# A change to a kernel

A Trainium2 kernel in Tile. Each change is traced through the code before it is run; then its result is given, and at the end why.

## The inputs

From the reference program:

~~~python
D_MODEL = 1024
BATCH = 1
SEQ = 512
DEPTH = 2
CHUNK = 64
N_MIXERS = 2
N_CONV_LAYERS = (DEPTH + 1) // 2
N_SSD_LAYERS = DEPTH // 2
N_MOD = 6
EPS = 1e-6
SC_WIDTH = 3
M_EXPAND = 2
M_D_INNER = M_EXPAND * D_MODEL
M_HEAD_DIM = 64
M_N_HEADS = M_D_INNER // M_HEAD_DIM
M_N_GROUPS = 8
M_HEADS_PER_GROUP = M_N_HEADS // M_N_GROUPS
M_D_STATE = 128
M_CONV_WIDTH = 4
M_CONV_DIM = M_D_INNER + 2 * M_N_GROUPS * M_D_STATE
M_IN_DIM = M_D_INNER + M_CONV_DIM + M_N_HEADS
SSD_CHUNK = CHUNK
D_FF = -(-8 * D_MODEL // (3 * 256)) * 256
DEPTH_2 = 1
HEAD_DIM = 64
A_HEADS = 8
A_KV_HEADS = 2
A_WINDOW = 128
B_HEADS = 8
B_KV_GROUPS = 2
CMP_BLOCK = 32
CMP_STRIDE = 16
CMP_HIDDEN = 256
SLC_BLOCK = 64
SLC_TOPK = 16
NSA_WINDOW = 512
NUM_BUCKETS = 32
MAX_DISTANCE = 128
D_FF_2 = 2816
CONV_WIDTH = 3
Q_BLOCK = 128
NEG = -1e30
BIG = 1e30
A_Q_DIM = A_HEADS * HEAD_DIM
A_KV_DIM = A_KV_HEADS * HEAD_DIM
B_Q_DIM = B_HEADS * HEAD_DIM
B_KV_DIM = B_KV_GROUPS * HEAD_DIM
def setup_inputs(seed=0):
    out = dict(first_inputs(seed))
    for name, value in second_inputs(seed + 1).items():
        if name != "x":
            out[name + "_2"] = value
    return out
def setup_inputs(seed=0):
    import zlib
    import numpy as np
    out = dict(_drawn_inputs(seed))
    spreads = {}
    factors = {'m_conv_b': 7.031,
     'm_d': 3.149,
     'm_norm_g': 8.0,
     'norm_mix_2': 8.0,
     'attn_sinks_2': 64.0,
     'cmp_pos_k_2': 8.0,
     'cmp_pos_v_2': 11.042,
     'norm_ffn_2': 4.268,
     'conv_b_2': 8.0}
    for name, (base, spread) in spreads.items():
        noise = np.random.default_rng([zlib.crc32(name.encode()), seed]).standard_normal(out[name].shape)
        drawn = base * np.exp(spread * noise) if base else spread * noise
        out[name] = __import__('jax').numpy.asarray(drawn.astype(out[name].dtype))
    for name, factor in factors.items():
        out[name] = (out[name] * factor).astype(out[name].dtype)
    return out
~~~

## The kernel

This version passes the check below. Parts that the changes do not touch are left out, as marked.

~~~python
import math
from contextlib import ExitStack
import numpy as np
import concourse.bass as bass
import concourse.tile as tile
from concourse import mybir
from concourse._compat import with_exitstack
from concourse.masks import make_identity
import concourse._compat as _compat
def _warn_once_fixed(msg, *args, **kwargs):
    pass
_compat.warn_once_per_call_stack = _warn_once_fixed
_compat.log.warn_once_per_call_stack = _warn_once_fixed
try:
    import concourse.bass as _b
    _b.log.warn_once_per_call_stack = _warn_once_fixed
except Exception:
    pass
F32 = mybir.dt.float32
F32R = mybir.dt.float32r
BF16 = mybir.dt.bfloat16
AF = mybir.ActivationFunctionType
OP = mybir.AluOpType
PSUM = bass.MemoryType.PSUM
EPS = 1e-6
D = 1024
T = 512
FF = 2816
KD = 8
KF = 22
def dram(ap, off, pat):
    return bass.AP(tensor=ap.tensor, offset=ap.offset + off, ap=pat)
class WeightStream:
    def __init__(self, nc, pool, raw_bufs, split_bufs):
        self.nc, self.pool = nc, pool
        self.rb, self.sb = raw_bufs, split_bufs
        self.items, self.subs = [], []
        self.loaded = self.split = self.used = 0
    def add(self, loads, shape, subs):
        self.items.append({"loads": loads, "shape": shape, "raw": None})
        for s in subs:
            self.subs.append((len(self.items) - 1, s))
    def add_in(self, w, cols, kd=KD, group=128):
        n = sum(c for _, c in cols)
        row = w.shape[-1]
        loads, o = [], 0
        for c0, c in cols:
            loads.append(((slice(None), slice(o, o + c)), dram(w, c0, [[row, 128], [128 * row, kd], [1, c]])))
            o += c
        subs = [(slice(None), slice(j, min(j + group, n))) for j in range(0, n, group)]
        self.add(loads, [kd, n], subs)
    def add_out(self, w, half, k0, nk):
        row = w.shape[-1]
        src = dram(w, k0 * 128 * row + half * 512, [[row, 128], [128 * row, nk], [1, 512]])
        subs = [(slice(j, min(j + 2, nk)), slice(None)) for j in range(0, nk, 2)]
        self.add([((slice(None), slice(None)), src)], [nk, 512], subs)
    def _load(self, upto):
        while self.loaded < min(upto + 1, len(self.items)):
            it = self.items[self.loaded]
            a, b = it["shape"]
            raw = self.pool.tile([128, 2048], F32, name="wraw", bufs=self.rb)
            it["raw"] = raw[:, :a * b].rearrange("p (a b) -> p a b", b=b)
            for (sa, sb), src in it["loads"]:
                self.nc.sync.dma_start(it["raw"][:, sa, sb], src)
            self.loaded += 1
    def _split(self, upto):
        while self.split < min(upto + 1, len(self.subs)):
            i, s = self.subs[self.split]
            self._load(i)
            raw = self.items[i]["raw"][:, s[0], s[1]]
            a, b = raw.shape[1], raw.shape[2]
            h = self.pool.tile([128, 1024], F32R, name="wh", bufs=self.sb)
            l = self.pool.tile([128, 1024], F32R, name="wl", bufs=self.sb)
            h = h[:, :a * b].rearrange("p (a b) -> p a b", b=b)
            l = l[:, :a * b].rearrange("p (a b) -> p a b", b=b)
            self.nc.scalar.activation(h, raw, AF.Copy)
            self.nc.vector.tensor_tensor(l, raw, h.bitcast(F32), OP.subtract)
            self.subs[self.split] = (i, (h, l))
            last = self.split + 1 == len(self.subs) or self.subs[self.split + 1][0] != i
            self.split += 1
            if last:
                self._load(i + self.rb)
    def prefetch(self, n):
        self._split(self.used + n - 1)
    def get(self, ahead=None):
        k = self.used
        self.used += 1
        self._split(k + (self.sb - 1 if ahead is None else ahead))
        return self.subs[k][1]
@with_exitstack
def kernel_body(ctx: ExitStack, tc: tile.TileContext, I, out, stop=None):
    nc = tc.nc
    pe, act, dve, pool, sync = nc.tensor, nc.scalar, nc.vector, nc.gpsimd, nc.sync
    const = ctx.enter_context(tc.tile_pool(name="const", bufs=1))
    wpool = ctx.enter_context(tc.tile_pool(name="wpool", bufs=3))
    keep = ctx.enter_context(tc.tile_pool(name="keep", bufs=1))
    phase = {}
    dpool = ctx.enter_context(tc.tile_pool(name="dpool", bufs=1, space=bass.MemoryType.DRAM))
    ctx.enter_context(tc.manual_schedule())
    ws = WeightStream(nc, wpool, 2, 4)
    def ps(name="ps"):
        return phase["psum"][1].tile([128, 512], F32, name=name, bufs=phase["banks"][name])
    def open_pool(key, name, **kw):
        st = ExitStack()
        phase[key] = (st, st.enter_context(tc.tile_pool(name=name, bufs=1, **kw)))
    def open_psum(name, **banks):
        if "psum" in phase:
            close_pool("psum")
        phase["banks"] = banks
        open_pool("psum", name, space=PSUM)
    def close_pool(key):
        phase.pop(key)[0].close()
    def work(shape, name, bufs=1, dt=F32):
        return phase["work"][1].tile(shape, dt, name=name, bufs=bufs)
    def hidden():
        return phase["hid"][1].tile([128, T], F32, name="hid", bufs=phase["nhid"])
    def tmp(name="t512", bufs=None, n=512, dt=F32):
        return work([128, n], name, bufs or phase.get("ntmp", 4), dt)
    def col(name="c1", bufs=8, n=1):
        return keep.tile([128, n], F32, name=name, bufs=bufs)
    open_psum("psum0", ps=5, py=2, pf=1)
    ident = const.tile([128, 128], F32, name="ident")
    make_identity(nc, ident)
    ones = const.tile([128, 128], F32, name="ones")
    nc.gpsimd.memset(ones, 1.0)
    def plan():
        def outw(w, nk):
            for half in range(2):
                for k in range(0, nk, 4):
                    ws.add_out(w, half, k, min(4, nk - k))
# ... lines 131 to 149 left out
        def cmp_w1(w, i):
            ws.add([((slice(None), slice(None)), dram(w, i * 512 * 256, [[256, 128], [128 * 256, 4], [1, 256]]))],
                   [4, 256], [(slice(None), slice(None))])
# ... lines 153 to 176 left out
    def columns(src, rows, name, where=const):
        dst = where.tile([128, rows], F32, name=name)
        parts = []
        for r0 in range(0, rows, 128):
            n = min(128, rows - r0)
            t = work([128, 128], "tcol", 9)
            pool.dma_start(t[:n], dram(src, r0 * 128, [[128, n], [1, 128]]))
            parts.append((r0, n, t))
        def rest():
            for r0, n, t in parts:
                p = ps()
                pe.transpose(p[:, :n], t[:n], ident[:n, :n])
                dve.tensor_copy(dst[:, r0:r0 + n], p[:, :n])
        return dst, rest
    open_pool("ada", "ada")
    open_pool("work", "w0")
    c_col = const.tile([128, 8], F32, name="c_col")
    t8 = work([8, 128], "t8")
    sync.dma_start(t8, dram(I["c"], 0, [[128, 8], [1, 128]]))
    p0 = ps()
    pe.transpose(p0[:, :8], t8, ident[:8, :8])
    act.activation(c_col, p0[:, :8], AF.Silu)
    mod = dpool.tile([24, 512], F32, name="mod")
    ada_ps = {}
    def ada_tile(shape, name, bufs):
        return phase["ada" if "ada" in phase else "work"][1].tile(shape, F32, name=name, bufs=bufs)
    def ada_load(n, s, bufs, queue):
        t = ada_tile([128, 2048], "big", bufs)
        queue.dma_start(t.rearrange("p (k c) -> p k c", k=2),
                        dram(I["ada_w"], 2 * s * 128 * 12288 + n * D, [[12288, 128], [128 * 12288, 2], [1, D]]))
        return t
    ada_in = {}
    def ada_begin(n):
        i, s, k = n // 6, (n // 3) % 2, n % 3
        b, g = ada_tile([128, 512], "yg", 4)[:64], None
        dve.memset(b, 0.0)
        for q in range(2):
            sync.dma_start(b[32 * q:32 * q + 1, :], dram(I["ada_b"], n * D + q * 512, [[512, 1], [1, 512]]))
        if k == 1:
            dve.tensor_scalar(b, b, 1.0, None, op0=OP.add)
        if k:
            g = ada_tile([128, 512], "yg", 4)[:64]
            dve.memset(g, 1.0)
            for q in range(2):
                sync.dma_start(g[32 * q:32 * q + 1, :], dram(I["norm_g"], (4 * i + 2 * s + k - 1) * D + q * 512, [[512, 1], [1, 512]]))
        ada_in[n] = b, g
    def ada_step(n, s, raw, tag="py"):
        if s == 0:
            ada_ps[n] = ps(tag)
            for q in range(2):
                pe.matmul(ada_ps[n][32 * q:32 * q + 32, :], ones[32 * q:32 * q + 1, :32], ada_in[n][0][32 * q:32 * q + 1, :],
                          start=True, stop=False, tile_position=(32 * q, 32 * q))
        for k in range(2):
            for q in range(2):
                z = 32 * (2 * k + q)
                pe.matmul(ada_ps[n][z:z + 32, :], c_col[:, 2 * s + k:2 * s + k + 1].to_broadcast([128, 32]),
                          raw[:, D * k + 512 * q:D * k + 512 * q + 512], start=(s == 0 and k == 1), stop=(s == 3),
                          tile_position=(0, z))
    def ada_end(n):
        g, p = ada_in.pop(n)[1], ada_ps.pop(n)
        o = ada_tile([128, 512], "yg", 4)[:64]
        act.activation(o, p[64:], AF.Copy)
        dve.tensor_tensor(o, o, p[:64], OP.add)
        if g is not None:
            dve.tensor_tensor(o, o, g, OP.mult)
        for q in range(2):
            sync.dma_start(mod[2 * n + q:2 * n + q + 1, :], o[32 * q:32 * q + 1, :])
        return o
    class Ada:
        def __init__(self, rows, bufs):
            self.todo = [(n, s) for n in rows for s in range(4)]
            self.bufs, self.ready = bufs, []
            ada_begin(rows[0])
            for _ in range(bufs):
                self.load()
        def load(self):
            n = len(self.ready)
            if n < len(self.todo):
                self.ready.append(ada_load(*self.todo[n], self.bufs, pool))
        def step(self):
            if self.todo:
                n, s = self.todo.pop(0)
                ada_step(n, s, self.ready.pop(0))
                self.load()
                if s == 3:
                    ada_end(n)
                    if self.todo:
                        ada_begin(n + 1)
    def row(name, n):
        t = work([128, D], name)
        pool.dma_start(t, dram(mod[0:1, 0:1], n * D, [[0, 128], [1, D]]))
        return t
    def bcast(name, src, off, n=D):
        t = work([128, n], name)
        pool.dma_start(t, dram(src, off, [[0, 128], [1, n]]))
        return t
    x = []
    saved = dpool.tile([T, D], F32, name="saved")
    def open_x(name, src):
        open_pool("x", name, side="right")
        x[:] = [phase["x"][1].tile([128, D + 1], F32, name=f"x{b}") for b in range(4)]
        for b in range(4):
            pool.memset(x[b][:, D:], 32.0 * math.sqrt(EPS))
            sync.dma_start(x[b][:, :D], dram(src, b * 128 * D, [[D, 128], [1, D]]))
    open_pool("early", "early", side="right")
    early = phase["early"][1]
    mhalf = const.tile([128, 8], F32, name="mhalf")
    pool.memset(mhalf, -0.5)
    def rsqrt(v, n=1):
        y = col(f"r{n}", 4, n)
        pool.tensor_tensor(y, v, mhalf[:, :n], OP.pow)
        return y
    def mean_square(src, n, name="ms"):
        m = col(name, 6)
        junk = work([128, D + 1], "junk", 1, BF16)
        act.activation(junk[:, :n], src, AF.Square, scale=1.0 / 32.0, accum_out=m)
        return m
    class Split:
        def __init__(self):
            self.h = [keep.tile([128, 4, T], F32R, name=f"xh{i}") for i in range(2)]
            self.l = [keep.tile([128, 4, T], F32R, name=f"xl{i}") for i in range(2)]
            self.first = []
        def H(self, kt):
            return self.h[kt // 4][:, kt % 4, :]
        def L(self, kt):
            return self.l[kt // 4][:, kt % 4, :]
    hx = {}
    def hrow(b):
        if "hrow" not in phase or b % 2 == 0:
            phase["hrow"] = ada_tile([128, 2 * D], "big", phase["nbig"])
        return phase["hrow"][:, b % 2 * D:b % 2 * D + D]
    def scale_rows(b, A):
        h = hx[b] = hrow(b)
        if len(A) == 1:
            dve.tensor_tensor(h, x[b][:, :D], A[0], OP.mult)
        else:
            for i in range(2):
                sl = slice(512 * i, 512 * i + 512)
                dve.tensor_tensor(h[:, sl], x[b][:, sl], A[i], OP.mult)
    def diagonal(r):
        d = work([128, 128], "diag", 2)
        dve.tensor_scalar(d, ident, r, None, op0=OP.mult)
        return d
    def turn(b, diag, B, X, tag):
        h = hx.pop(b)
        r = []
        for i in range(2):
            p = ps(tag)
            for k in range(4):
                kt = 4 * i + k
                o = p[:, k * 128:(k + 1) * 128]
                if B is not None:
                    lhsT, rhs = B(kt)
                    pe.matmul(o, lhsT, rhs, start=True, stop=False)
                pe.matmul(o, h[:, kt * 128:(kt + 1) * 128], diag, start=(B is None), stop=True)
            p3 = p.rearrange("p (k t) -> p k t", k=4)
            act.activation(X.h[i][:, :, b * 128:(b + 1) * 128], p3, AF.Copy)
            r.append(p3)
        return r
    def low(b, r, X):
        sl = slice(b * 128, (b + 1) * 128)
        for i in range(2):
            dve.tensor_tensor(X.l[i][:, :, sl], r[i], X.h[i][:, :, sl].bitcast(F32), OP.subtract)
    def shift_rows(n):
        t = work([8, 128], "shift")
        pool.dma_start(t, dram(mod[0:1, 0:1], n * D, [[128, 8], [1, 128]]))
        return lambda kt: (t, ident[:8, kt:kt + 1].to_broadcast([8, 128]))
    def gemm_in(X, w, p, n=128, nk=KD, o=0):
        wh, wl = w
        for kt in range(nk):
            a, b = wh[:, kt, o:o + n], wl[:, kt, o:o + n]
            pe.matmul(p[:n], a, X.H(kt), start=(kt == 0), stop=False)
            pe.matmul(p[:n], a, X.L(kt), start=False, stop=False)
            pe.matmul(p[:n], b, X.H(kt), start=False, stop=(kt == nk - 1))
        return p
    def gemm_half(X, w, p, n, half):
        wh, wl = w
        s = slice(256 * half, 256 * half + 256)
        for kt in range(KD):
            a, b = wh[:, kt, :n], wl[:, kt, :n]
            pe.matmul(p[:n, s], a, X.H(kt)[:, s], start=(kt == 0), stop=False)
            pe.matmul(p[:n, s], a, X.L(kt)[:, s], start=False, stop=False)
            pe.matmul(p[:n, s], b, X.H(kt)[:, s], start=False, stop=(kt == KD - 1))
    class First:
        def __init__(self, X, ns):
            self.X, self.ns, self.w, self.p = X, ns, [], []
        def begin(self, upto):
            while len(self.w) < min(upto, len(self.ns)):
                i = len(self.w)
                self.w.append(ws.get(len(self.ns) - 1 - i))
                self.p.append(ps())
                gemm_half(self.X, self.w[i], self.p[i], self.ns[i], 0)
        def end(self):
            for i, n in enumerate(self.ns):
                gemm_half(self.X, self.w[i], self.p[i], n, 1)
                if i < len(self.ns) - 1:
                    ws.prefetch(i + 1)
            self.X.first = list(zip(self.p, self.ns))
    def gx(X, n=128, tag="ps"):
        if X.first:
            p, m = X.first.pop(0)
            assert m == n
            return p
        return gemm_in(X, ws.get(), ps(tag), n=n)
    TAIL = 4
    class OutHalf:
        def __init__(self, hid, nk, half, bufs=5):
            self.hid, self.nk, self.half, self.bufs = hid, nk, half, bufs
            self.banks = None
            self.tail = TAIL if half else 2
            self.parts, self.W, self.k = {}, {}, 0
        def split(self, k):
            if k < self.nk and k not in self.parts:
                h = work([128, T], "hh", self.bufs, F32R)
                l = work([128, T], "hl", self.bufs, F32R)
                act.activation(h, self.hid[k], AF.Copy)
                dve.tensor_tensor(l, self.hid[k], h.bitcast(F32), OP.subtract)
                self.parts[k] = (h, l)
        def mm(self, k, b):
            if self.banks is None:
                self.banks = [ps(t) for t in (("py", "py", "pf", "ps") if self.half else ("ps",) * 4)]
            h, l = self.parts[k]
            wh, wl = self.W[k]
            s = slice(b * 128, (b + 1) * 128)
            pe.matmul(self.banks[b], h[:, s], wh, start=(k == 0), stop=False)
            pe.matmul(self.banks[b], h[:, s], wl, start=False, stop=False)
            pe.matmul(self.banks[b], l[:, s], wh, start=False, stop=(k == self.nk - 1))
        def weights(self, k):
            if k % 2 == 0:
                w = ws.get(2 if self.half and k > self.nk - self.tail else None)
                for j in range(2):
                    self.W[k + j] = (w[0][:, j, :], w[1][:, j, :])
        def early(self, upto, last=6):
            k = self.k
            while k < upto:
                self.split(k)
                if k + 1 < last:
                    self.split(k + 1)
                self.weights(k)
                for b in range(4):
                    self.mm(k, b)
                k += 1
            self.k = k
# ... lines 420 to 430 left out
                for k in range(nk - self.tail, nk):
                    self.mm(k, b)
                done(b, self.banks[b])
    def sublayer_out(hid, nk, G, A, B, first=None, gain=None, save=False, begun=None):
        yg, ss, t, r1, ms, dg, tp = {}, {}, {}, {}, {}, {}, {}
        X = Split() if first else None
        F = First(X, first) if first else None
        def half_done(b, bank):
            if gain is not None:
                xb = x[b][:, :512]
                dve.scalar_tensor_tensor(xb, bank, gain, xb, op0=OP.mult, op1=OP.add)
                return
            m = mean_square(bank, 512)
            ss[b] = col("ss", 4)
            pool.tensor_scalar(ss[b], m, EPS, None, op0=OP.add)
            yg[b] = work([128, 512], "yg", 4)
            dve.tensor_tensor(yg[b], bank, G[:, :512], OP.mult)
        def stats(b, bank):
            if gain is not None:
                t[b] = bank
                return
            m = mean_square(bank, 512)
            t[b] = tmp()
            dve.tensor_tensor(t[b], bank, G[:, 512:], OP.mult)
            v = col("v1", 4)
            pool.tensor_tensor(v, m, ss[b], OP.add)
            r1[b] = rsqrt(v)
        def update(b):
            lo, hi = x[b][:, :512], x[b][:, 512:D]
            if gain is None:
                dve.scalar_tensor_tensor(lo, yg[b], r1[b], lo, op0=OP.mult, op1=OP.add)
            dve.scalar_tensor_tensor(hi, t[b], gain if gain is not None else r1[b], hi, op0=OP.mult, op1=OP.add)
            if save:
                pool.dma_start(saved[b * 128:(b + 1) * 128, :], x[b][:, :D])
            ms[b] = mean_square(x[b], D + 1)
        def normed(b):
            ms[b] = rsqrt(ms[b])
            if first:
                scale_rows(b, [A])
        def tail_done(b, bank):
            if not first:
                stats(b, bank)
                update(b)
# ... lines 474 to 489 left out
            if b == 3:
# ... lines 491 to 493 left out
                finish_first(X, F, B, dg, tp, lambda: dg.__setitem__(3, diagonal(ms[3])))
        (begun or OutHalf(hid, nk, 0)).run(half_done)
        OutHalf(hid, nk, 1).run(tail_done)
        return X
    def finish_first(X, F, B, dg, tp, last_diag):
        if 1 not in tp:
            tp[1] = turn(1, dg[1], B, X, "ps")
            low(1, tp[1], X)
        F.begin(2)
        tp[2] = turn(2, dg[2], B, X, "py")
        low(2, tp[2], X)
        last_diag()
        F.begin(4)
        tp[3] = turn(3, dg[3], B, X, "py")
        low(3, tp[3], X)
        F.end()
    def conv(src, taps, bias):
        y = tmp()
        n = len(taps)
        act.activation(y, src, AF.Identity, bias=bias, scale=taps[-1])
        for d in range(1, n):
            dve.scalar_tensor_tensor(y[:, d:], src[:, :T - d], taps[n - 1 - d], y[:, d:], op0=OP.mult, op1=OP.add)
        return y
# ... lines 517 to 531 left out
                hid.append(h)
        return hid
    def swiglu(X, fill=None):
        hid = []
        for j in range(0, KF, 2):
            g = []
            for _ in range(2):
                p = gx(X)
                t = tmp()
                act.activation(t, p, AF.Silu)
                g.append(t)
            if fill and j:
                fill()
            for i, t in enumerate(g):
                p = gx(X)
                if fill and j > 2:
                    fill()
                h = hidden()
                dve.tensor_tensor(h, t, p, OP.mult)
                hid.append(h)
        return hid
    def ssd(X):
        wp = phase["work"][1]
        G, R, P = 8, 4, 64
        upper = work([128, 128], "upper")
        pool.memset(upper, 1.0)
        pool.affine_select(upper, upper, pattern=[[1, 128]], compare_op=OP.is_ge, fill=0.0, base=0,
                           channel_multiplier=-1)
        brow = work([128, 32], "brow")
        arow = work([128, 32], "arow")
        drow = work([128, 32], "drow")
# ... lines 563 to 573 left out
        S = [128, 4, 32]
        v, u, s, s2, q, dt = (work([128, 128], n) for n in ("dv", "du", "dte", "ds", "dq", "dt"))
        cs, dte, dec, csT = u, s, s2, dtT
        csd = dpool.tile([32, T], F32, name="csd")
        def b3(r):
            return r[:, None, :].to_broadcast(S)
        def r3(t):
            return t.rearrange("p (c h) -> p c h", c=4)
# ... lines 582 to 600 left out
        def sum_step():
            pc = ps()
            pe.matmul(pc[:, :128], upper, v, start=True, stop=True)
            pe.matmul(pc[:, 128:256], ones, v, start=True, stop=True)
            dve.tensor_copy(cs, pc[:, :128])
            dve.tensor_tensor(dte, pc[:, 128:256], cs, OP.subtract)
            act.activation(dte, dte, AF.Exp)
            act.activation(dec, pc[:, 128:256], AF.Exp)
            dve.tensor_tensor(dte, dte, dt, OP.mult)
        def row_step():
            pt = ps()
            for c in range(4):
                pe.matmul(pt[:32, 128 * c:128 * c + 128], v[:, 32 * c:32 * c + 32], upper, start=True, stop=True)
            act.activation(csT[:32], pt[:32], AF.Copy)
            pool.dma_start(csd, csT[:32])
            load_cs(0)
# ... lines 617 to 619 left out
        def gemm(n):
            banks[n] = gx(X, tag={4: "py", 5: "pf"}.get(n % 6, "ps"))
        def pre(g, i):
            f = (2 * g, 2 * g + 1, 16 + g, 24 + g)[i]
            st.setdefault(g, {})[f"y{i}"] = conv(banks.pop(6 * g + i), [mconv[:, 32 * k + f:32 * k + f + 1] for k in range(4)],
                                                 mconvb[:, f:f + 1])
        def fin(g, i):
            d = st[g]
            name = ("x0", "x1", "B", "C")[i]
            d[name] = work([128, T], "f" + name, 2 if i < 2 else 1)
            act.activation(d[name], d.pop(f"y{i}"), AF.Silu)
        def post(g, i):
            if i < 4:
                pre(g, i)
                fin(g, i)
            else:
                z = st[g][f"z{i - 4}"] = work([128, T], "z", 2)
                act.activation(z, banks.pop(6 * g + i), AF.Silu)
        def cut(c):
            return slice(128 * c, 128 * c + 128)
        def decays(g):
            d = st[g]
            csb = d["csb"]
            seg = d["seg"] = work([128, R, T], "seg")
            for h in range(R):
                for c in range(4):
                    k = 32 * c + 4 * g + h
                    dve.tensor_scalar(seg[:, h, cut(c)], csb[:, h, cut(c)], cs[:, k:k + 1], 0.0,
                                      op0=OP.subtract, op1=OP.min)
        def seg_exp(g):
            seg = st[g]["seg"]
            act.activation(seg, seg, AF.Exp)
        def ce_exp(g):
            d = st[g]
            csb = d["csb"]
            ce = d["ce"] = work([128, R, 384], "ce")
            act.activation(ce, csb[:, :, 128:], AF.Exp)
            load_cs(g + 1)
        def load_cs(g):
            if g < G:
                csb = st.setdefault(g, {})["csb"] = work([128, R, T], "csb")
                pool.dma_start(csb, dram(csd[0:1, 0:1], 4 * g * T, [[0, 128], [T, R], [1, T]]))
        def part1(g):
            d = st[g]
            p = ps()
            for c in range(4):
                pe.matmul(p[:, cut(c)], d["B"][:, cut(c)], d["C"][:, cut(c)], start=True, stop=True)
            mm = work([128, T], "mm", 2)
            dve.tensor_tensor(mm.rearrange("p (c t) -> p c t", c=4), p.rearrange("p (c t) -> p c t", c=4),
                              upper[:, None, :].to_broadcast([128, 4, 128]), OP.mult)
            dve.tensor_tensor(d["seg"], d["seg"], mm[:, None, :].to_broadcast([128, R, T]), OP.mult)
            dve.tensor_tensor(d["ce"], d["ce"],
                              d["C"][:, None, 128:].to_broadcast([128, R, 384]), OP.mult)
        def turn_b(g):
            d = st[g]
            p = ps()
            for c in range(3):
                pe.transpose(p[:, cut(c)], d["B"][:, cut(c)], ident)
            bt = d["bt"] = work([128, 384], "bt")
            act.activation(bt, p[:, :384], AF.Copy)
# ... lines 680 to 692 left out
        def part3(g):
# ... lines 694 to 697 left out
            for c in range(3):
                if c != 1:
                    p = ps()
                pp.append(p[:, 256 * (c % 2):256 * (c % 2) + 256])
                pe.matmul(pp[c], d["bt"][:, cut(c)], d["xde"][:, c, :], start=True, stop=True)
            for c in range(3):
                S1 = work([128, 256], "state", 3)
# ... lines 705 to 712 left out
        def part4(g, j):
            d = st[g]
            p = ps("py")
            for e in range(2):
                h = 2 * j + e
                for c in range(4):
                    o = p[64 * e:64 * e + 64, cut(c)]
                    pe.matmul(o, d["xdt"][:, c, 64 * h:64 * h + 64], d["seg"][:, h, cut(c)], start=True, stop=(c == 0),
                              tile_position=(0, 64 * e))
                    if c:
                        pe.matmul(o, d["S"][c][:, 64 * h:64 * h + 64], d["ce"][:, h, cut(c - 1)], start=False, stop=True,
                                  tile_position=(0, 64 * e))
            y = tmp()
            f = 2 * g + j
# ... lines 727 to 731 left out
        def part5(g):
            d = st[g]
            p = ps("pf" if g == G - 1 else "ps")
            for c in range(4):
                for j in range(2):
                    pe.matmul(p[:, c:c + 1], d[f"sq{j}"][:, cut(c)], ones[:, :1], start=(j == 0), stop=(j == 1))
            v = col("v4", 2, 4)
            dve.tensor_scalar(v, p[:, :4], EPS, None, op0=OP.add)
            d["r"] = rsqrt(v, 4)
        def part6(g):
            d = st.pop(g)
            p = ps("pf" if g == G - 1 else "ps")
            for c in range(4):
                pe.matmul(p[:, cut(c)], d["r"][:, c:c + 1].to_broadcast([128, 128]), ident, start=True, stop=True)
            for j in range(2):
                h = hidden()
                f = 2 * g + j
                dve.scalar_tensor_tensor(h, d[f"z{j}"], mnorm[:, f:f + 1], p, op0=OP.mult, op1=OP.mult)
                hid.append(h)
        todo = {}
        def at(n, *fs):
            todo.setdefault(n, []).extend(fs)
        def do(f, *a):
            return lambda: f(*a)
# ... lines 756 to 764 left out
        for g in range(1, G):
# ... lines 766 to 776 left out
            at(n + 5, do(post, g, 5))
            if not end:
                at(n + 5, do(part3, g), do(part1, g))
            if not end:
                at(n + 7, do(part4, g, 0), do(part4, g, 1))
                at(n + 8, do(part5, g))
# ... lines 783 to 785 left out
        for n in range(6 * G):
            gemm(n)
            for f in todo.pop(n, []):
                f()
        out.early(1)
# ... lines 791 to 832 left out
    def attention(X):
        att = phase["att"][1]
        yB = att.tile([128, 4, T], F32, name="yB")
        def near_bias(k):
            t = work([128, 8, 256], "bias")
            pool.dma_start(t, dram(bias_rep[0:1, 0:1, 0:1], 127 + 8 * k * 384, [[16 * 384 - 1, 128], [384, 8], [1, 256]]))
            return t
# ... lines 840 to 855 left out
        def halves(e):
            return slice(64 * e, 64 * e + 64), slice(64 - 64 * e, 128 - 64 * e)
        def q_stack(p, g):
            r = []
            a, b = halves(g)
            for e in range(2):
                t = work([128, T], "qs", 8, F32R)
                o = halves(e)[0]
                act.activation(t[a], p[o], AF.Copy, scale=0.125)
                dve.scalar_tensor_tensor(t[b], p[o], 0.125, t[a].bitcast(F32), op0=OP.mult, op1=OP.subtract)
                r.append(t)
            return r
        def k_stack(p, n):
            l = work([128, T], f"kl{n}", 1, F32R)
            r = []
            for g in range(2):
                h = work([128, T], f"kh{n}", 2, F32R)
                a, b = halves(g)
                act.activation(h[a], p[a], AF.Copy)
                act.activation(h[b], p[a], AF.Copy)
                dve.tensor_tensor(l[a], p[a], h[a].bitcast(F32), OP.subtract)
                r.append((h, l))
            return r
        def qk(out, q, k, g, keys):
            a = halves(g)[0]
            pe.matmul(out, q, k[0][:, keys], start=True, stop=False)
            pe.matmul(out, q[a], k[1][a, keys], start=False, stop=True)
        def v_copy(p):
            t = tmp()
            act.activation(t, p, AF.Copy)
            return t
        def v_stack(t, n):
            q = ps()
            for c in range(4):
                pe.transpose(q[:, 128 * c:128 * c + 128], t[:, 128 * c:128 * c + 128], ident)
            v = work([128, 2, 4, 128], f"v{n}", 1, F32R)
            q4 = q.rearrange("p (c g e) -> p g c e", c=4, g=2)
            for g in range(2):
                act.activation(v[:, g, :, :64], q4[:, g], AF.Copy)
                dve.tensor_tensor(v[:, g, :, 64:], q4[:, g], v[:, g, :, :64].bitcast(F32), OP.subtract)
            return v
        def gemm_steps(out, n=128, X=X, nk=KD, w=None, o=0):
            wh, wl = w or ws.get(2)
            p = ps("pf")
            for kt in range(nk):
                a, b = wh[:, kt, o:o + n], wl[:, kt, o:o + n]
                pe.matmul(p[:n], a, X.H(kt), start=(kt == 0), stop=False)
                pe.matmul(p[:n], a, X.L(kt), start=False, stop=False)
                pe.matmul(p[:n], b, X.H(kt), start=False, stop=(kt == nk - 1))
                yield
            out.append(p)
        class Compress:
            def __init__(self, z, pos, key):
                self.z, self.pos, self.key = z, pos, key
                t = att.tile([128, T], F32, name="ga", bufs=8)
                u = att.tile([128, T], F32, name="ga", bufs=8)
                self.blk, self.u = t[:, :256], t[:, 256:]
                self.h, self.l = u[:, :256].bitcast(F32R), u[:, 256:].bitcast(F32R)
                self.prepare(0)
            def prepare(self, s):
                blk = self.blk.rearrange("p (m g c) -> p m g c", m=4, g=2)
                pool.memset(blk[:, :, :, 31:], 0.0)
                for g in range(2):
                    a = self.z[g][:, 8 * s:8 * s + 8]
                    a = bass.AP(tensor=a.tensor, offset=a.offset, ap=[list(a.ap[0]), [2, 4], [16, 31]])
                    dve.tensor_tensor(blk[:, :, g, :31], a, self.pos[:, 4 * s:4 * s + 4, None].to_broadcast([128, 4, 31]),
                                      OP.add)
                act.activation(self.h, self.blk, AF.Copy)
                dve.tensor_tensor(self.l, self.blk, self.h.bitcast(F32), OP.subtract)
# ... lines 925 to 939 left out
            def gelu(self, p):
                h, u = self.blk[:64], self.u[:64]
                act.activation(h, p, AF.Copy)
                act.activation(u, p, AF.Square)
                dve.tensor_scalar(u, u, 0.044715, 1.0, op0=OP.mult, op1=OP.add)
                dve.tensor_tensor(u, u, h, OP.mult)
                act.activation(u, u, AF.Tanh, scale=math.sqrt(2 / math.pi))
                dve.scalar_tensor_tensor(h, u, 1.0, h, op0=OP.add, op1=OP.mult)
            def hidden(self):
                p = ps()
                for j in range(2):
                    pe.transpose(p[:, 64 * j:64 * j + 64], self.blk[:64, 128 * j:128 * j + 128], ident[:64, :64])
                self.hT = self.u[:, :128]
                act.activation(self.hT, p[:, :128], AF.Copy, scale=0.5)
                later(2, self.out)
# ... lines 955 to 980 left out
            def __init__(self, pairs):
                self.pairs = pairs
            def H(self, kt):
                return self.pairs[kt // 2][0][:, kt % 2, :]
            def L(self, kt):
                return self.pairs[kt // 2][1][:, kt % 2, :]
        def fillers():
            b = []
            def wait(key, n):
                while done[key] < n:
                    yield "unit"
            cmp = []
            for key, pos in (("kc", pos_k), ("vc", pos_v)):
# ... lines 994 to 996 left out
                for g in range(2):
                    t = att.tile([128, T], F32, name="ga", bufs=8)
# ... lines 999 to 1003 left out
            def k_sel():
                yield from gemm_steps(b)
                val["ks"] = k_stack(b.pop(), 1)
            def v_sel():
                yield from gemm_steps(b)
                t = v_copy(b.pop())
                later(3, lambda: val.__setitem__("vs", v_stack(t, 1)))
# ... lines 1011 to 1014 left out
                def turned():
                    p = ps()
                    for c in range(4):
                        pe.transpose(p[:, 24 * c:24 * c + 24], t[:24, 128 * c:128 * c + 128], ident[:24, :24])
                    gates = work([128, 4, 3, 8], "gates")
                    dve.tensor_scalar(gates, p[:, :96].rearrange("p (c h b) -> p c b h", c=4, h=8), 1.0, 0.5,
                                      op0=OP.add, op1=OP.mult)
                    val["gates"] = gates
                later(3, turned)
            def queries(g):
                r = []
                for _ in range(2):
                    yield from gemm_steps(b)
                    r += q_stack(b.pop(), g)
                val[f"qB{g}"] = r
            def products():
                yield from k_sel()
                yield from v_sel()
                yield from gate()
                yield from wait("S", 4)
                yield from queries(0)
# ... lines 1036 to 1053 left out
            YA = Parts(yA)
            for h in range(2):
                a = []
                for _ in range(4):
                    yield from gemm_steps(b)
                    t = att.tile([128, T], F32, name="ga", bufs=8)
# ... lines 1060 to 1067 left out
            for i in range(8):
                yield from gemm_steps(b)
                if i % 2 == 0:
                    t = att.tile([128, 2, T], F32R, name="ya", bufs=4).bitcast(F32)
# ... lines 1072 to 1074 left out
        fill = fillers()
        soon = []
        def later(n, f):
            soon.append([n, f])
        def tick():
            r = next(fill, "end")
            if r != "unit":
                for e in list(soon):
                    e[0] -= 1
                    if e[0] < 0:
                        soon.remove(e)
                        e[1]()
            return r
        def pump(n):
            while n > 0 and tick() not in ("unit", "end"):
                n -= 1
        def drain(key):
            while key not in val:
                assert tick() != "unit"
        class Unit:
            def __init__(self, kind, g, qb):
                self.kind, self.g, self.qb = kind, g, qb
                self.nk = {"a": 256 if qb else 128, "c": 32}.get(kind, 128 * (qb + 1))
                self.nb = max(1, self.nk // 128)
                self.per = min(4, 512 // self.nk)
                self.hs = slice(4 * g, 4 * g + 4)
                self.P = [None] * 4
                self.t = {}
                self.banks = 4 // self.per
                self.z = None
            def scores(self, i):
# ... lines 1106 to 1108 left out
                else:
                    drain(f"qB{g}")
                    q = val[f"qB{g}"]
                    if "b" not in bias:
                        bias["b"] = near_bias(1)
                q = [t[:, 128 * qb:128 * qb + 128] for t in (q[4 * g:4 * g + 4] if kind == "a" else q)]
# ... lines 1115 to 1119 left out
                if kind == "c":
# ... lines 1121 to 1124 left out
                    P = work([128, 4, 32], "Pc", 2)
# ... lines 1126 to 1144 left out
                for r in range(self.per * i, self.per * i + self.per):
                    P = self.P[r] = Pi[:, (r % self.per) * nk:(r % self.per) * nk + nk]
# ... lines 1147 to 1174 left out
            def weights(self):
# ... lines 1176 to 1181 left out
                if kind != "a":
                    drain("gates")
                    dve.tensor_tensor(z, z, val["gates"][:, self.qb, "csw".index(kind), self.hs], OP.mult)
                if kind == "c" and self.qb == 0:
                    dve.tensor_scalar(z, z, late, None, op0=OP.mult)
                d = self.d = work([128, 4, 128], "wdiag", 1)
                dve.tensor_tensor(d, ident[:, None, :].to_broadcast([128, 4, 128]), z[:, :, None].to_broadcast([128, 4, 128]),
                                  OP.mult)
            def turn(self, c):
                n = min(128, self.nk)
                p = ps()
                for r in range(4):
                    P = self.P[:, r, :] if self.kind == "c" else self.P[r]
                    pe.matmul(p[:n, 128 * r:128 * r + 128], P[:, n * c:n * c + n], self.d[:, r, :], start=True, stop=True)
                h = work([128, T], "pth", 2, F32R)
                l = work([128, T], "ptl", 2, F32R)
                act.activation(h[:n], p[:n], AF.Copy)
                dve.tensor_tensor(l[:n], p[:n], h[:n].bitcast(F32), OP.subtract)
                self.t[c] = h[:n], l[:n]
            def values(self, c):
                kind, g, qb, nb = self.kind, self.g, self.qb, self.nb
                key = {"a": "vA", "c": "vc", "s": "vs", "w": "vw"}[kind]
                drain(key)
                if kind in "ac" and c == 0:
                    Y[0] = ps("py")
                kb0 = qb + 1 - nb if kind == "a" else 0
                v = val[key][:, g, :] if kind == "c" else val[key][:, g, kb0 + c, :]
                h, l = self.t.pop(c)
                pe.matmul(Y[0], v, h, start=(kind in "ac" and c == 0), stop=False)
                pe.matmul(Y[0], v, l, start=False, stop=(kind in "aw" and c == nb - 1))
                if kind in "aw" and c == nb - 1:
                    return self.collect, Y[0]
            def collect(self, Yb):
# ... lines 1215 to 1222 left out
                if self.kind == "a":
                    if qb == 0:
                        yA.append([att.tile([128, 2, T], F32R, name="ya", bufs=4) for _ in range(2)])
# ... lines 1226 to 1229 left out
        Y = [None]
        val["qA"] = []
        for _ in range(4):
            val["qA"] += q_stack(gx(X), len(val["qA"]) // 4)
        val["kA"] = k_stack(gx(X), 0)
        t = v_copy(gx(X))
        open_psum("psum1", ps=4, py=2, pf=2)
        units = [Unit("a", g, qb) for g in range(2) for qb in range(4)]
        units += [Unit(k, g, qb) for g in range(2) for qb in range(4) for k in "csw"]
# ... lines 1239 to 1243 left out
        slot = None
        for d in sorted(due, reverse=True):
            for u in reversed(due[d]):
                for i in reversed(range(u.banks)):
                    slot = d if slot is None or d < slot else slot
                    while len(tasks.get(slot, [])) >= PER_SLOT and slot > -3:
                        slot -= 1
                    tasks.setdefault(slot, []).insert(0, (u, i))
# ... lines 1252 to 1275 left out
        while tick() != "end":
            pass
        open_psum("psum2", ps=5, py=2, pf=1)
        return yB, ga, gb
    PER_SLOT = 2
    def pace(i):
        return 6 if i < 14 else 4
    class Split4:
        def __init__(self, y, name):
            self.h = work([128, 4, T], name + "h", 1, F32R)
            self.l = work([128, 4, T], name + "l", 1, F32R)
            act.activation(self.h, y, AF.Copy)
            dve.tensor_tensor(self.l, y, self.h.bitcast(F32), OP.subtract)
        def H(self, kt):
            return self.h[:, kt, :]
        def L(self, kt):
            return self.l[:, kt, :]
    def merge(yB, ga, gb):
        YB = Split4(yB, "yb")
        hid = []
        for k in range(8):
            if k % 2 == 0:
                w = ws.get()
            p = gemm_in(YB, w, ps(), nk=4, o=128 * (k % 2))
            h = hidden()
            dve.scalar_tensor_tensor(h, gb[k], 1.0, p, op0=OP.add, op1=OP.mult)
            dve.tensor_tensor(h, h, ga[k], OP.add)
            hid.append(h)
        return hid
# ... lines 1305 to 1316 left out
    bias_row = dpool.tile([16, 384], F32, name="bias_row")
    bias_rep = dpool.tile([128, 16, 384], F32, name="bias_rep")
    cmp_bias = const.tile([128, 8, 55], F32, name="cmp_bias")
    tables = bias_tables()
    next(tables)
    raws = {}
    for n in (1, 0):
        ada_begin(n)
        raws[n] = [ada_load(n, s, 4, sync) for s in range(4)] if n else []
        if n:
            open_x("x0", I["x"])
    next(tables)
    for p in params:
        p[1]()
    rows = {}
    for n in (1, 0):
        for s in range(4):
            ada_step(n, s, raws[n][s], "pf")
            if n:
                raws[0].append(ada_load(0, s, 4, sync))
        if n:
            ws._load(ws.rb - 1)
            rows[1] = ada_end(1)
            A = []
            for q in range(2):
                p = ps()
                pe.matmul(p, ones[32 * q:32 * q + 1, :], rows[1][32 * q:32 * q + 1, :], start=True, stop=True)
                A.append(p)
            r0 = [rsqrt(mean_square(x[b], D + 1)) for b in range(4)]
            dg = {b: diagonal(r0[b]) for b in range(2)}
    scale_rows(0, A)
    rows[0] = ada_end(0)
    scale_rows(1, A)
    def B(kt):
        q = kt // 4
        return rows[0][32 * q:32 * q + 1, 128 * (kt % 4):128 * (kt % 4) + 128], ones[32 * q:32 * q + 1, :]
    X = Split()
    F = First(X, [128] * 4)
    tp = {}
    for b in range(4):
        if b < 2:
            tp[b] = turn(b, dg[b], B, X, "py")
            low(b, tp[b], X)
            scale_rows(b + 2, A)
            dg[b + 2] = diagonal(r0[b + 2])
    finish_first(X, F, B, dg, tp, lambda: None)
    ada = Ada((2, 3, 4), 4)
    close_pool("work")
    phase["nhid"] = 8
    open_pool("hid", "h0")
    open_pool("work", "w1")
    hid = []
    def fill_a(k):
        ada.step()
    for j in range(0, 8, 2):
        k = 3 * (j // 2)
        cs = []
        for _ in range(2):
            p = gx(X)
            t = tmp()
            act.activation(t, p, AF.Copy)
            cs.append(t)
        fill_a(k)
        ys = []
        for i in range(2):
            p = gx(X)
            u = tmp()
            dve.tensor_tensor(u, cs[i], p, OP.mult)
            f = j + i
# ... lines 1386 to 1393 left out
    X = sublayer_out(hid, 8, row("rowG", 2), row("rowA", 4), shift_rows(3), [128] * 4)
    close_pool("work")
    close_pool("hid")
    close_pool("ada")
    phase.update(nhid=KF, nbig=1)
    open_pool("hid", "h5")
    open_pool("work", "w9")
    ada = Ada(range(5, 12), 1)
    hid = swiglu(X, ada.step)
    X = sublayer_out(hid, KF, row("rowG", 5), row("rowA", 7), shift_rows(6), [32, 128, 128, 128])
    close_pool("work")
# ... lines 1405 to 1414 left out
    X = sublayer_out(hid, 16, row("rowG", 8), row("rowA", 10), shift_rows(9), [128] * 4, begun=begun)
# ... lines 1416 to 1421 left out
    X = sublayer_out(hid, KF, row("rowG", 11), bcast("rowA", I["norm_mix_2"], 0), None, [128] * 4, save=True)
# ... lines 1423 to 1440 left out
    X = sublayer_out(hid, 8, None, bcast("rowA", I["norm_ffn_2"], 0), None, [128] * 4, gain=0.5)
# ... lines 1442 to 1452 left out
_INS = ['x', 'c', 'ada_w', 'ada_b', 'norm_g', 'a_w_in', 'a_conv_w', 'a_w_out', 'm_w_in', 'm_conv_w', 'm_conv_b',
# ... lines 1454 to 1457 left out
_OUTS = [((1, 512, 1024), 'float32')]
def _onehot():
    import numpy as _np
    def bucket(d):
        if d < 16:
            return d
        return min(31, 16 + int(math.log(d / 16) / math.log(8) * 16))
# ... lines 1465 to 1473 left out
_CONSTS = {"t5_onehot": _onehot()}
def kernel(**inputs):
# ... lines 1476 to 1482 left out
    for name in _INS + list(_CONSTS):
        a = _np.ascontiguousarray(_CONSTS[name] if name in _CONSTS else inputs[name])
        arrays[f"in_{name}_dram"] = a
        args[name] = nc.dram_tensor(f"in_{name}_dram", a.shape, _mybir.dt.from_np(a.dtype), kind="ExternalInput").ap()
    outs = [nc.dram_tensor(f"out_{i}_dram", s, _mybir.dt.from_np(_np.dtype(d)), kind="ExternalOutput").ap()
# ... lines 1488 to 1493 left out
~~~

## The check

Each version is built for the chip and then run in the instruction-level simulator with its race detector on. The run must end, and the outputs must be finite and agree with the reference within bounds. A version can fail by a data race, a semaphore race, a deadlock, NaN or inf, wrong values, a read of memory that it has not written, or a refusal by the build. The simulator fills memory that was never written with NaN and refuses most reads of bytes that still belong to an earlier tile. Tile gives a tile its slot at its first write; tiles of one tag take their slots in the order in which the code first writes them, while other ready work may be reordered; a deadlock over slots is found when the kernel is built. The race detector takes semaphore waits and drains, with what follows from them, as order. Queue order serves between TensorE's matmuls and transposes, except in the row-tile case below; on another engine it does not order a compute instruction's write after an earlier compute instruction's read, whatever the distance. It also counts as data races, when nothing orders them, two engines on one PSUM bank and 32-partition quadrant, reads included; two matmuls from different row tiles of one tiling mode into one bank and quadrant; and two Pool instructions in which different Q7 cores both read or both write the same 16 partitions, the cores being counted from each operand's start partition. A wait on an engine's compute instruction covers its earlier compute instructions. Most reads of SBUF or PSUM bytes last written under another tensor's name are refused, padding included.

## Change 1, to the kernel above

~~~diff
--- before.py
+++ after.py
@@ -197,7 +197,7 @@
     pe.transpose(p0[:, :8], t8, ident[:8, :8])
     act.activation(c_col, p0[:, :8], AF.Silu)
     mod = dpool.tile([24, 512], F32, name="mod")
-    ada_ps = {}
+    ada_ps, ada_acc = {}, {}
     def ada_tile(shape, name, bufs):
         return phase["ada" if "ada" in phase else "work"][1].tile(shape, F32, name=name, bufs=bufs)
     def ada_load(n, s, bufs, queue):
@@ -220,9 +220,9 @@
             for q in range(2):
                 sync.dma_start(g[32 * q:32 * q + 1, :], dram(I["norm_g"], (4 * i + 2 * s + k - 1) * D + q * 512, [[512, 1], [1, 512]]))
         ada_in[n] = b, g
-    def ada_step(n, s, raw, tag="py"):
+    def ada_first(n, s, raw):
         if s == 0:
-            ada_ps[n] = ps(tag)
+            ada_ps[n] = ps("pf")
             for q in range(2):
                 pe.matmul(ada_ps[n][32 * q:32 * q + 32, :], ones[32 * q:32 * q + 1, :32], ada_in[n][0][32 * q:32 * q + 1, :],
                           start=True, stop=False, tile_position=(32 * q, 32 * q))
@@ -232,11 +232,32 @@
                 pe.matmul(ada_ps[n][z:z + 32, :], c_col[:, 2 * s + k:2 * s + k + 1].to_broadcast([128, 32]),
                           raw[:, D * k + 512 * q:D * k + 512 * q + 512], start=(s == 0 and k == 1), stop=(s == 3),
                           tile_position=(0, z))
-    def ada_end(n):
+    def ada_first_end(n):
         g, p = ada_in.pop(n)[1], ada_ps.pop(n)
         o = ada_tile([128, 512], "yg", 4)[:64]
         act.activation(o, p[64:], AF.Copy)
         dve.tensor_tensor(o, o, p[:64], OP.add)
+        if g is not None:
+            dve.tensor_tensor(o, o, g, OP.mult)
+        return o
+    def ada_step(n, s, raw):
+        if s == 0:
+            ada_acc[n] = ada_tile([128, D], "acc", 1)
+        acc = ada_acc[n]
+        for k in range(2):
+            c = c_col[:, 2 * s + k:2 * s + k + 1]
+            r = raw[:, D * k:D * k + D]
+            if s == 0 and k == 0:
+                dve.tensor_scalar(acc, r, c, None, op0=OP.mult)
+            else:
+                dve.scalar_tensor_tensor(acc, r, c, acc, op0=OP.mult, op1=OP.add)
+    def ada_end(n):
+        (b, g), acc, p = ada_in.pop(n), ada_acc.pop(n), ps("py")
+        for q in range(2):
+            pe.matmul(p[32 * q:32 * q + 32, :], ones[:, :32], acc[:, 512 * q:512 * q + 512], start=True, stop=True,
+                      tile_position=(0, 32 * q))
+        o = ada_tile([128, 512], "yg", 4)[:64]
+        dve.tensor_tensor(o, p[:64], b, OP.add)
         if g is not None:
             dve.tensor_tensor(o, o, g, OP.mult)
         for q in range(2):
@@ -246,7 +267,6 @@
         def __init__(self, rows, bufs):
             self.todo = [(n, s) for n in rows for s in range(4)]
             self.bufs, self.ready = bufs, []
-            ada_begin(rows[0])
             for _ in range(bufs):
                 self.load()
         def load(self):
@@ -254,14 +274,16 @@
             if n < len(self.todo):
                 self.ready.append(ada_load(*self.todo[n], self.bufs, pool))
         def step(self):
+            if ada_acc:
+                n, = ada_acc
+                if n not in ada_in:
+                    ada_begin(n)
+                elif not self.todo or self.todo[0][0] != n:
+                    ada_end(n)
             if self.todo:
                 n, s = self.todo.pop(0)
                 ada_step(n, s, self.ready.pop(0))
                 self.load()
-                if s == 3:
-                    ada_end(n)
-                    if self.todo:
-                        ada_begin(n + 1)
     def row(name, n):
         t = work([128, D], name)
         pool.dma_start(t, dram(mod[0:1, 0:1], n * D, [[0, 128], [1, D]]))
@@ -443,7 +465,7 @@
             m = mean_square(bank, 512)
             ss[b] = col("ss", 4)
             pool.tensor_scalar(ss[b], m, EPS, None, op0=OP.add)
-            yg[b] = work([128, 512], "yg", 4)
+            yg[b] = ada_tile([128, 512], "yg", 4)
             dve.tensor_tensor(yg[b], bank, G[:, :512], OP.mult)
         def stats(b, bank):
             if gain is not None:
@@ -1331,12 +1353,12 @@
     rows = {}
     for n in (1, 0):
         for s in range(4):
-            ada_step(n, s, raws[n][s], "pf")
+            ada_first(n, s, raws[n][s])
             if n:
                 raws[0].append(ada_load(0, s, 4, sync))
         if n:
             ws._load(ws.rb - 1)
-            rows[1] = ada_end(1)
+            rows[1] = ada_first_end(1)
             A = []
             for q in range(2):
                 p = ps()
@@ -1345,7 +1367,7 @@
             r0 = [rsqrt(mean_square(x[b], D + 1)) for b in range(4)]
             dg = {b: diagonal(r0[b]) for b in range(2)}
     scale_rows(0, A)
-    rows[0] = ada_end(0)
+    rows[0] = ada_first_end(0)
     scale_rows(1, A)
     def B(kt):
         q = kt // 4
~~~

### Trace

1. Hunks in order.
 - `ada_ps, ada_acc = {}, {}`: a new dictionary for running sums.
 - `ada_step` becomes `ada_first`, with its bank fixed to `ps("pf")`. Matmuls and tile positions stay.
 - `ada_end` is split. `ada_first_end` keeps the old sum but has no store into `mod`. The new `ada_step` accumulates on DVE into `"acc"`, [128, 1024] F32, one buffer. The new `ada_end` sums over partitions with two matmuls into one `"py"` bank, adds `b`, multiplies by `g`, and stores to `mod`.
 - `Ada.__init__` loses `ada_begin(rows[0])`.
 - `Ada.step` puts begin and end at the head of a later call and loses the end after `s == 3`.
 - `half_done`: `yg[b]` moves from `work` to `ada_tile`, tag `"yg"`, 4 slots.
 - The start of the body calls `ada_first` and `ada_first_end` for rows 1 and 0.

2. Rows 0 and 1 lose their store. Is `mod[0:4]` read? The printed reads are `row(...)` and `shift_rows(...)` with n = 2 to 9 and 11 (3, 6 and 9 through `shift_rows`). Rows 0 and 1 are used straight from SBUF through `rows[0]` and `rows[1]`. No printed line reads `mod[0:4]`, so the missing store is harmless.

3. Operands of the new `ada_step`. `c_col[:, 2*s+k : +1]` is a [128,1] F32 scalar, `raw` and `acc` are F32 in SBUF and all start at partition 0. For s=0, k=0, `dve.tensor_scalar(acc, r, c, ...)` writes all 1024 columns. The other seven trips add in place at the same addresses. c_col columns 0 to 7 are covered, and each raw tile holds two k blocks of 1024. The arithmetic is the old contraction.

4. Operands of the new `ada_end`. `ones[:, :32]` has K=128 and M=32, and the moving operand is 512 columns, one bank. q=0 writes partitions 0-31 and q=1 writes 32-63, with `tile_position=(0, 32 * q)` matching. These are column tiles on the same rows, in different quadrants; the Trainium skill's PSUM page lets column tiles share a bank on disjoint partitions. Each has `start=True, stop=True`, so its quadrant is cleared and overwritten. DVE reads `p[:64]`, all written. `b` is zero except rows 0 and 32, the only rows stored. With one PSUM input this is legal on DVE, and the values agree.

5. `step` by hand for `Ada((2, 3, 4), 4)`; `todo` holds 12 pairs.
 - Call 1: `ada_acc` is empty; (2,0) runs and creates `ada_acc[2]`.
 - Call 2: 2 is not in `ada_in`, so `ada_begin(2)`; then (2,1).
 - Calls 3 and 4: `todo[0][0]` is 2, so no end; (2,2) and (2,3) run.
 - Call 5: `todo[0]` is (3,0), so `ada_end(2)`; then (3,0).
 - Call 9: `ada_end(3)`, then (4,0). Call 10: `ada_begin(4)`, then (4,1). Call 12: (4,3).
 - `ada_end(4)` needs call 13, through `not self.todo`.
 The old code ended row 4 inside call 12. N rows now need 4N+1 calls instead of 4N.

6. Is there a 29th call in the second phase? `Ada(range(5, 12), 1)` has 7 rows, 28 pairs. In `swiglu`, j runs 0, 2, ..., 20. `if fill and j` fires for 10 values. `if fill and j > 2` fires for 9 values times two i, 18. The total is exactly 28. Call 28 does (11,3), and `ada_end(11)` is not reached. `ada_acc` keeps row 11, and `mod[22:24]` has no store in the printed code. Later `row("rowG", 11)` reads those two rows. Lines 1405 to 1414 and 1416 to 1421 are left out and unchanged. This is a missing write to DRAM that is read afterwards.

7. Is there a 13th call in the first phase? Four `j` trips print one `fill_a(k)` each; lines 1386 to 1393 are left out. The old code needed 12 calls, and `k = 3 * (j // 2)` steps by three per trip, which agrees with three calls a trip, 12 in all. The exact number is not printed. The next steps take 12, as the printed stride suggests.

8. State at the first `sublayer_out` on that count: `ada_in[4]` holds `b` and `g`, since 4 % 3 = 1 makes `g` exist. Both are `ada_tile([128, 512], "yg", 4)` in pool `ada`, still open. Does anything read them later? Yes: the second phase's first step finds `ada_acc == {4}`, 4 in `ada_in`, and `todo[0] == (5, 0)`, so it calls `ada_end(4)`, whose `dve.tensor_tensor(o, p[:64], b, OP.add)` and multiply by `g` are the last accesses. Before it, `row("rowA", 4)` has already read `mod[8:10]` unwritten.

9. Slots of `"yg"` in that phase. `half_done` now takes `yg[0]` to `yg[3]` from the same pool and tag. The first half calls it for b = 0 to 3, and `yg[b]` is last read in `update(b)`, called from the second half's `tail_done`; the run loop is partly left out, but `OutHalf(hid, nk, 1).run(tail_done)` follows the first `.run(half_done)`. So four `yg` tiles are wanted alive at once, plus `b4` and `g4`: six against `bufs` 4. `yg[0]` and `yg[1]` take the free slots. The first write of `yg[2]` must wait for a slot held by `b4` or `g4` until `ada_end(4)`, or by `yg[0]` until `update(0)`.

10. Can that wait be met? `ada_end(4)` comes a phase later, behind the whole sublayer and behind closing pool `ada`, and its reads are on DVE, behind `yg[2]`'s own DVE write. `update(0)` is also a later DVE instruction. The body enters `tc.manual_schedule()`, which points to written order. In that order the DVE write of `yg[2]` waits for DVE work queued behind it: a slot cycle. In the old version `sublayer_out` had its own four `yg` slots in `work`, so the overlap did not exist.

11. The remaining places. In the second phase `b11` and `g11` have no later printed reader, so their slots free after `ada_begin(11)`, and `yg` there fits. `"acc"` with one buffer: `ada_acc[n+1]` is first written after `ada_end(n)` has issued its matmuls, in the same call, and Tile adds that wait. `"py"` has 2 banks, and `ada_end` gives its bank back after one DVE read. SBUF: `"acc"` adds 4 KiB per partition while `work` loses four 2 KiB `yg` tiles in phase one, so no space fault appears.

12. Weighing. The arithmetic and the matmuls are sound; the fault is the call count. Row 11 lacks its store by the fully printed `swiglu` loop, which alone would give an unwritten DRAM read in simulation. Row 4 is also left open if phase one makes 12 calls, and its held `b` and `g` collide with the shared `yg` slots. A slot cycle is met at build, before any simulated read. The forecast is a deadlock over `"yg"`, with the unwritten read of `mod` as the next most likely face.

Verdict before the run: it deadlocks (chance of passing: 6 in 100).

### Result

The version deadlocked.

~~~text
DeadlockException: Deadlock detected!
Tile wraw_1671 (needed by I-1672, InstDMACopy from kernel.py::64) is waiting for a slot of tag 'wraw' (without tag= or offset=, a tile's tag is its name) of pool 'wpool' (bufs=2); all of that tag's slots are held by wraw_1491, wraw_1569.
Tile yg_1644 (needed by I-1645, InstTensorTensor from kernel.py::469) is waiting for a slot of tag 'yg' (without tag= or offset=, a tile's tag is its name) of pool 'ada' (bufs=4); all of that tag's slots are held by yg_1318, yg_1323, yg_1618, yg_1631.
Tile wh_1709 (needed by I-1711, InstActivation from kernel.py::76) is waiting for a slot of tag 'wh' (without tag= or offset=, a tile's tag is its name) of pool 'wpool' (bufs=4); all of that tag's slots are held by wh_1529, wh_1565, wh_1603, wh_1667.
If the tiles on a line above must be live at the same time, raise bufs= for their tag or give some of them another tag.
  line 1511, in kernel: with _tile.TileContext(nc) as tc:
~~~

## Trying a fix

Steps 5 and 8 to 10 found this: `yg_1644` is the write of `yg[2]` in `half_done`, `yg_1318` and `yg_1323` are row 4's `b` and `g`, and `yg_1618` and `yg_1631` are `yg[0]` and `yg[1]`. Ending the last row inside its own call also cures step 6.

~~~diff
--- before.py
+++ after.py
@@ -285,4 +285,6 @@
                 ada_step(n, s, self.ready.pop(0))
                 self.load()
+                if not self.todo:
+                    ada_end(n)
     def row(name, n):
         t = work([128, D], name)
~~~

Rows 4 and 11 now end in calls 12 and 28, so `mod` is stored before `row` reads it and `b`, `g` and `o` free their slots, leaving four for `yg[0]` to `yg[3]`. The other rows keep their deferred end. Remaining risks are a first phase with fewer than 12 calls, which the old code would not have survived either, and the 4 KiB of `acc` beside 22 hidden tiles in the second phase, whose space total is not printed. Chance of passing: 84 in 100.

The patched version passed the check.

The patched version passed, though it was not run on a chip. The patch cures the fault: the open last row is closed inside its phase. It gives up the deferred `ada_end` for the last row of each phase. By the code, an extra `ada.step()` before each of the first two `sublayer_out` calls should also do, but that was not run. That row 4 ends in call 12 rests on left-out lines. Row 11's store was not tested alone.

## Why change 1 failed

The rule is that a slot stays taken until its tile's last access, so a first write cannot wait for an access that itself cannot run before that write. Here the accesses that would free a slot are DVE instructions queued behind the write. It comes from the code and the message. Before the change, `ada_end` ran inside the `s == 3` call, and `half_done` took its `yg` tiles from `work`.

On a chip. The build stops while the instructions are being ordered, so no program exists and nothing reaches a chip.

The trace in hindsight. The forecast was right, and by the real cause. Step 9 decided it: six tiles on four slots.

Step 7's twelve calls rested on left-out lines, as it said; the two early holders in the message bear out that row 4 was still open.

Two steps slip harmlessly. Step 2, "n = 2 to 9 and 11": `row("rowA", 10)` also reads, so n is 2 to 11. Step 4, "`b` is zero except rows 0 and 32": for `k == 1` the added 1.0 makes the other rows 1.0, though only rows 0 and 32 are stored.

The second fault, in step 6, holds by count: a DRAM row must be stored before it is read, and row 11 needed a 29th call that `swiglu` does not make. No run showed the unwritten reads of `mod` in steps 6 and 8, since the build stopped first; the patched version stores row 11 in call 28.

To carry over. When a change moves a step's closing work to the head of a later call, count the calls in every phase against steps plus one. When it also moves tiles to a shared tag, count those live together, unfinished ones included, against `bufs`.
